# A change to a kernel

A Trainium2 kernel in raw Bass. Each change is traced through the code before it is run; then its result is given, and at the end why.

## The inputs

From the reference program:

~~~python
D_MODEL = 1024
BATCH = 1
SEQ = 1024
DEPTH = 1
CHUNK = 64
NORM_EPS = 1e-6
ROPE_THETA = 500000.0
HEAD_DIM = 64
ATT_HEADS = (D_MODEL // 2) // HEAD_DIM
ATT_KV_HEADS = ATT_HEADS // 4
Q_PER_KV = ATT_HEADS // ATT_KV_HEADS
ATT_ROT_DIM = HEAD_DIM // 4
IDX_HEADS = 8
IDX_DIM = 32
IDX_ROT_DIM = IDX_DIM // 4
TOPK_MAX = 256
Q_BLOCK = 128
ATT_WIDTH = ATT_HEADS * HEAD_DIM
MLSTM_HEAD_DIM = 128
MLSTM_HEADS = (D_MODEL // 2) // MLSTM_HEAD_DIM
MLSTM_WIDTH = MLSTM_HEADS * MLSTM_HEAD_DIM
CONV_WIDTH = 4
MIX_WIDTH = ATT_WIDTH + MLSTM_WIDTH
PROJ_SIZES = (
    ATT_WIDTH,
    ATT_KV_HEADS * HEAD_DIM,
    ATT_KV_HEADS * HEAD_DIM,
    IDX_HEADS * IDX_DIM,
    IDX_DIM,
    IDX_HEADS,
    MLSTM_WIDTH,
    MLSTM_WIDTH,
    MLSTM_WIDTH,
    MLSTM_HEADS,
    MLSTM_HEADS,
    MLSTM_WIDTH,
)
PROJ_WIDTH = sum(PROJ_SIZES)
N_EXPERTS = 32
TOP_K = 4
EXPERT_DIM = D_MODEL
SWIGLU_ALPHA = 1.702
SWIGLU_LIMIT = 7.0
EXPERT_BLOCK = 128
_drawn_inputs = setup_inputs
def setup_inputs(seed: int = 0) -> dict:
    key = jax.random.key(seed)
    ks = jax.random.split(key, 20)
    def nrm(k, shape, scale):
        return jax.random.normal(k, shape, jnp.float32) * scale
    return {
        'x': nrm(ks[0], (BATCH, SEQ, D_MODEL), 1.0),
        'mix_norm_w': 1.0 + nrm(ks[1], (DEPTH, D_MODEL), 0.02),
        'w_in': nrm(ks[2], (DEPTH, D_MODEL, PROJ_WIDTH), D_MODEL ** -0.5),
        'conv_w': nrm(ks[3], (DEPTH, CONV_WIDTH, 2 * MLSTM_WIDTH), CONV_WIDTH ** -0.5),
        'conv_b': nrm(ks[4], (DEPTH, 2 * MLSTM_WIDTH), 0.02),
        'igate_b': nrm(ks[5], (DEPTH, MLSTM_HEADS), 0.1),
        'fgate_b': 3.0 + nrm(ks[6], (DEPTH, MLSTM_HEADS), 0.5),
        'mlstm_norm_w': 1.0 + nrm(ks[7], (DEPTH, MLSTM_WIDTH), 0.02),
        'w_out': nrm(ks[8], (DEPTH, MIX_WIDTH, D_MODEL), MIX_WIDTH ** -0.5),
        'ffn_norm_w': 1.0 + nrm(ks[9], (DEPTH, D_MODEL), 0.02),
        'router_w': nrm(ks[10], (DEPTH, D_MODEL, N_EXPERTS), D_MODEL ** -0.5),
        'router_b': nrm(ks[11], (DEPTH, N_EXPERTS), 0.01),
        'w_gate_up': nrm(ks[12], (DEPTH, N_EXPERTS, D_MODEL, 2 * EXPERT_DIM), D_MODEL ** -0.5),
        'b_gate_up': nrm(ks[13], (DEPTH, N_EXPERTS, 2 * EXPERT_DIM), 0.02),
        'w_down': nrm(ks[14], (DEPTH, N_EXPERTS, EXPERT_DIM, D_MODEL), EXPERT_DIM ** -0.5),
        'b_down': nrm(ks[15], (DEPTH, N_EXPERTS, D_MODEL), 0.02),
        'final_norm_w': 1.0 + nrm(ks[16], (D_MODEL,), 0.02),
    }
def setup_inputs(seed=0):
    import zlib
    import numpy as np
    out = dict(_drawn_inputs(seed))
    spreads = {}
    factors = {'igate_b': 8.0, 'b_gate_up': 5.338, 'b_down': 6.181, 'final_norm_w': 2.856}
    for name, (base, spread) in spreads.items():
        noise = np.random.default_rng([zlib.crc32(name.encode()), seed]).standard_normal(out[name].shape)
        drawn = base * np.exp(spread * noise) if base else spread * noise
        out[name] = jnp.asarray(drawn.astype(out[name].dtype))
    for name, factor in factors.items():
        out[name] = (out[name] * factor).astype(out[name].dtype)
    return out
~~~

## The kernel

This version passes the check below. Parts that the changes do not touch are left out, as marked.

~~~python
from contextlib import ExitStack
import numpy as np
import concourse.bass as bass
from concourse import mybir
F32 = mybir.dt.float32
F32R = mybir.dt.float32r
I32 = mybir.dt.int32
U32 = mybir.dt.uint32
ALU = mybir.AluOpType
ACT = mybir.ActivationFunctionType
AX = mybir.AxisListType
P = 128
T = 1024
D = 1024
# ... lines 15 to 26 left out
E, TOP = 32, 4
# ... lines 28 to 33 left out
LARGE = 16
MAIN, OVER = P, P // 4
GROUPS = P // OVER
NLMAX = E
ROW_S, ROW_L, ROW_X = 0, LARGE, 2 * LARGE
ROW_O = ROW_X + NLMAX + 2
NROWS = ROW_O + LARGE + 2
# ... lines 41 to 113 left out
DEST_STEPS = 50
BE_STEPS = 10
# ... lines 116 to 118 left out
        self.eng, self.sem, self.n = eng, sem, 0
# ... lines 120 to 126 left out
class Semaphores:
    def __init__(self, sem):
# ... lines 129 to 131 left out
        self.ld_wn = sem("ld_wn")
# ... lines 133 to 175 left out
        self.st_mo0 = sem("st_mo0")
        self.st_mo1 = sem("st_mo1")
        self.a_lt = sem("a_lt")
        self.g_conv = sem("g_conv")
        self.a_silu = sem("a_silu")
        self.ld_mo0 = sem("ld_mo0")
        self.ld_mo1 = sem("ld_mo1")
        self.g_m1 = sem("g_m1")
        self.p_s1 = sem("p_s1")
        self.a_s1 = sem("a_s1")
        self.g_w = sem("g_w")
        self.p_nd = sem("p_nd")
        self.a_nd = sem("a_nd")
        self.a_dec = sem("a_dec")
        self.p_in = sem("p_in")
        self.a_in = sem("a_in")
        self.g_n = sem("g_n")
        self.p_up = sem("p_up")
        self.a_up = sem("a_up")
        self.g_st = sem("g_st")
        self.a_abs = sem("a_abs")
        self.g_h = sem("g_h")
        self.a_sq = sem("a_sq")
        self.g_rs = sem("g_rs")
        self.a_mt = sem("a_mt")
        self.a_hn = sem("a_hn")
        self.p_m3 = sem("p_m3")
        self.g_mix = sem("g_mix")
        self.p_s = sem("p_s")
        self.v_msk = sem("v_msk")
        self.v_nm = sem("v_nm")
        self.a_exp = sem("a_exp")
        self.p_pt = sem("p_pt")
        self.a_pt = sem("a_pt")
        self.p_pv = sem("p_pv")
        self.v_rs = sem("v_rs")
        self.v_arow = sem("v_arow")
        self.a_at = sem("a_at")
        self.a_qkhi = sem("a_qkhi")
        self.p_fold = sem("p_fold")
        self.v_qklo = sem("v_qklo")
        self.g_wolo = sem("g_wolo")
        self.ld_wo = sem("ld_wo")
        self.a_mxhi = sem("a_mxhi")
        self.v_mxlo = sem("v_mxlo")
        self.p_out = sem("p_out")
        self.v_x2 = sem("v_x2")
        self.st_x0 = sem("st_x0")
        self.st_x1 = sem("st_x1")
        self.v_h2 = sem("v_h2")
        self.st_h0 = sem("st_h0")
        self.st_h1 = sem("st_h1")
        self.p_h2t = sem("p_h2t")
        self.a_h2t = sem("a_h2t")
        self.p_lg = sem("p_lg")
        self.v_lg = sem("v_lg")
        self.ld_rw = sem("ld_rw")
        self.v_route = sem("v_route")
        self.a_gexp = sem("a_gexp")
        self.p_rank = sem("p_rank")
        self.v_dest = sem("v_dest")
        self.v_hot = sem("v_hot")
        self.st_be = sem("st_be")
        self.ld_bias = sem("ld_bias")
        self.a_bias = sem("a_bias")
        self.g_bias = sem("g_bias")
        self.v_be = sem("v_be")
        self.a_hot = sem("a_hot")
        self.v_idx = sem("v_idx")
        self.ld_g = [sem("ld_g%d" % k) for k in range(RING)]
        self.e_hi = sem("e_hi")
        self.e_lo = sem("e_lo")
        self.p_pc = sem("p_pc")
        self.e_sel = sem("e_sel")
        self.e_act = sem("e_act")
        self.e_sg = sem("e_sg")
        self.p_eat = sem("p_eat")
        self.e_ah = sem("e_ah")
        self.e_al = sem("e_al")
        self.e_y = sem("e_y")
        self.st_y = sem("st_y")
        self.g_cur = sem("g_cur")
        self.g_turn = sem("g_turn")
        self.ld_xg = sem("ld_xg")
        self.p_xt = sem("p_xt")
        self.e_xh = sem("e_xh")
        self.e_xl = sem("e_xl")
        self.ld_xo = sem("ld_xo")
        self.p_xo = sem("p_xo")
        self.e_yo = sem("e_yo")
        self.e_over = sem("e_over")
        self.e_xoh = sem("e_xoh")
        self.e_sgo = sem("e_sgo")
        self.p_ao = sem("p_ao")
        self.e_aoh = sem("e_aoh")
        self.st_yo = sem("st_yo")
        self.ld_x3 = [sem("ld_x3%d" % t) for t in range(2)]
        self.s_turn = sem("s_turn")
        self.st_o = sem("st_o")
def build(nc, I, out):
    def scratch(name, shape, dt):
        return nc.dram_tensor(name, shape, dt, kind="Internal").ap()
    with ExitStack() as ctx:
        base = nc.sbuf_base
        base += -base % 64
        limit = nc.sbuf_usable_end
        used = {}
        def at(name, offset, shape, dt=F32):
            n = 4 * int(np.prod(shape[1:]))
            assert base + offset + n <= limit, (name, offset, n, limit - base)
            used[name] = (offset, offset + n)
            return nc.alloc_sbuf_tensor_at(name, shape, dt, offset=base + offset)
        def sem(name):
            return ctx.enter_context(nc.semaphore(name))
        KB = 1024
        cst = at("cst", 0, [P, CW])
        small0 = 4 * CW + (-4 * CW) % 64
        cols = at("cols", small0, [P, COLS])
        o = small0 + 4 * COLS
        R0 = o
        def const(name, p0=0, p1=None, c0=0, c1=None):
            a, rows, w = CONST[name]
            return cst[p0:rows if p1 is None else p1, a + c0:a + (w if c1 is None else c1)]
        ident = const("ident")
        seen = cst[:, CONST["seen"][0]:CONST["seen"][0] + 2 * P]
        taken = [0]
# ... lines 302 to 411 left out
        F_ = R0
# ... lines 413 to 420 left out
        idxo = at("idxo", F_ + 99 * KB, [P, NROWS - ROW_O], I32)
        wgo = at("wgo", F_ + 99 * KB + 128, [P, NROWS - ROW_O])
        repo = at("repo", F_ + 99 * KB + 256, [P, NROWS - ROW_O])
        ath = at("ath", F_ + 100 * KB, [P, KC, P], F32R)
        atl = at("atl", F_ + 104 * KB, [P, KC, P], F32R)
        xg = at("xg", F_ + 112 * KB, [P, D])
# ... lines 427 to 439 left out
        wn3 = at("wn3", F_ + 175 * KB, [P, D])
        K0 = F_ + 180 * KB
        idx = at("idx", K0, [P, NROWS], I32)
# ... lines 443 to 445 left out
        bei = at("bei", K0 + 1536, [P, NROWS], I32)
# ... lines 447 to 451 left out
        gcur, gcuro, scur, scuro = [at(n_, K0 + 3840 + 32 * k_, [P, 1], I32) for k_, n_ in enumerate(
            ("gcur", "gcuro", "scur", "scuro"))]
# ... lines 454 to 478 left out
        h2_d = scratch("h2_d", (T + MAIN + OVER, D), F32)
        be_d = scratch("be_d", (NROWS, 1), I32)
        gu_w = I["w_gate_up"].rearrange("o e (c p) n -> (o e) p c n", p=P)
        dn_w = I["w_down"].rearrange("o e (c p) n -> (o e) p c n", p=P)
# ... lines 483 to 489 left out
        w_in = I["w_in"].rearrange("o (c p) n -> p (o c) n", p=P)
# ... lines 491 to 495 left out
        class Unit:
            def __init__(self, loop, a, b, kind):
                self.loop, self.a, self.b, self.kind = loop, a, b, kind
            def nth(self, per, k):
                return self.loop * (self.a * per) + (self.b * per + k)
# ... lines 501 to 507 left out
        XBANK = {"L": 6, "S": 2, "X": 2}
        XNEXT = {"L": 1, "S": 0, "X": 0}
        @block.sync
        def _(sp):
            for t in range(NT):
                if t >= XBUF:
                    sp.wait_ge(s.v_xn, t - XBUF + 1)
                sp.dma_start(xt[:, t % XBUF, :], I["x"][0, t * P:(t + 1) * P, :]).then_inc(ld_xt[t % XBUF], 16)
                if t == 0:
                    sp.dma_start(wnb[:], I["mix_norm_w"][0:1, :].to_broadcast([P, D])).then_inc(s.ld_wn, 16)
                if t == 1:
                    sp.dma_start(cst[:], I["c_const"]).then_inc(s.ld_const, 16)
# ... lines 520 to 523 left out
            sp.dma_start(igb[0:MH, :], I["igate_b"].rearrange("o h -> h o")).then_inc(s.ld_gate, 16)
            sp.dma_start(fgb[0:MH, :], I["fgate_b"].rearrange("o h -> h o")).then_inc(s.ld_gate, 16)
            sp.dma_start(carry[0:MH, :], I["c_carry"]).then_inc(s.ld_gate, 16)
            sp.dma_start(rope_i[:], I["c_rope_i"]).then_inc(s.ld_rope, 16)
            with nc.allow_non_contiguous_dma(reason="small columns"):
                for f in range(8):
                    for k in range(CONV):
                        sp.dma_start(convw[:, f, k:k + 1], I["conv_w"][0, k, f * P:(f + 1) * P].unsqueeze(1)).then_inc(s.ld_small, 16)
                    sp.dma_start(convb[:, f:f + 1], I["conv_b"][0, f * P:(f + 1) * P].unsqueeze(1)).then_inc(s.ld_small, 16)
                for h in range(MH):
                    sp.dma_start(mnw[:, h:h + 1], I["mlstm_norm_w"][0, h * P:(h + 1) * P].unsqueeze(1)).then_inc(s.ld_small, 16)
            for f in range(2, NFT):
# ... lines 536 to 538 left out
                if f == 5:
                    sp.wait_ge(s.a_relu, 48)
                    sp.wait_ge(s.p_is, 48)
                    sp.dma_start(rope_q[:], I["c_rope_q"]).then_inc(s.ld_rope, 16)
# ... lines 543 to 545 left out
            sp.wait_ge(st_mo[0], 32)
            sp.wait_ge(st_mo[1], 32)
            sp.wait_ge(s.p_ft, NFT)
            for c in range(NT):
                if c >= 2:
                    sp.wait_ge(s.g_mix, c - 1)
                sp.dma_start(m_o[:, c % 2, :, :], mo_d[:, :, c * P:(c + 1) * P].rearrange("h p t -> p h t")).then_inc(
                    (s.ld_mo0, s.ld_mo1)[c % 2], 16)
            sp.wait_ge(s.g_mix, NT)
            sp.wait_ge(s.p_up, NT)
            for c in range(KC):
                if c < 4:
                    for k in range(KVH):
                        sp.dma_start(wo_raw[c][HD * k:HD * k + HD, :],
                                     I["w_out"][0, HD * (4 * k + c):HD * (4 * k + c) + HD, :]).then_inc(s.ld_wo, 16)
                else:
                    sp.dma_start(wo_raw[c][:], I["w_out"][0, c * P:(c + 1) * P, :]).then_inc(s.ld_wo, 16)
            sp.wait_ge(s.a_at, NT)
            sp.dma_start(wn2[:], I["ffn_norm_w"][0:1, :].to_broadcast([P, D])).then_inc(s.ld_wn, 16)
            sp.dma_start(rw[:], I["router_w"].rearrange("o (c p) n -> p (o c) n", p=P)).then_inc(s.ld_rw, 16)
            sp.dma_start(rb[:], I["router_b"][0:1, :].to_broadcast([P, E])).then_inc(s.ld_rw, 16)
            for t in range(NT + 1):
                if t < NT:
                    if t >= 2:
                        sp.wait_ge(s.v_x2, t - 1)
                    sp.dma_start(xr[:, t % 2, :], I["x"][0, t * P:(t + 1) * P, :]).then_inc(ld_x[t % 2], 16)
                if t >= 1:
                    rows = slice((t - 1) * P, t * P)
                    sp.wait_ge(s.v_x2, t)
                    sp.dma_start(x2_d[rows, :], x2[:, (t - 1) % 2, :]).then_inc(st_x[(t - 1) % 2], 16)
                    sp.wait_ge(s.v_h2, t)
                    sp.dma_start(h2_d[rows, :], h2[:, (t - 1) % 2, :]).then_inc(st_h[(t - 1) % 2], 16)
            sp.dma_start(slots[:], I["c_slots"]).then_inc(s.ld_bias, 16)
            for h in range(2):
                rows = slice(E * h, E * h + E)
                sp.dma_start(braw[rows, 0:2 * D], I["b_gate_up"][0, :, :]).then_inc(s.ld_bias, 16)
                sp.dma_start(braw[rows, 2 * D:3 * D], I["b_down"][0, :, :]).then_inc(s.ld_bias, 16)
            sp.wait_ge(s.v_dest, SORTED_STEPS)
            sp.dma_start(be_d[0:E, :].rearrange("r o -> o r"), bei[0:1, 0:E]).then_inc(s.st_be, 16)
            sp.wait_ge(s.st_be, 16)
            def load(u, m, e):
                before = u.kind if m >= RING else {"L": "S", "S": "L", "X": "X"}[u.kind]
                if before == "L":
                    sp.wait_ge(s.p_pc, u.nth(PIECES, m + 1))
                else:
                    sp.wait_ge(s.e_lo, u.nth(PIECES, m + 1))
                slot = m % RING
                if m < 8:
                    c0, k0 = D * (m // 2 % 2) + 512 * (m // 4), 4 * (m % 2)
                    src = gu_w[bass.ds(e, 1), :, k0:k0 + 4, c0:c0 + 512].rearrange("o p c n -> (o p) c n")
                    sp.dma_start(gu_piece(e_raw, slot), src).then_inc(s.ld_g[slot], 16)
                else:
                    k0 = 2 * (m - 8)
                    src = dn_w[bass.ds(e, 1), :, k0:k0 + 2, :].rearrange("o p c n -> (o p) c n")
                    sp.dma_start(dn_piece(e_raw, slot), src).then_inc(s.ld_g[slot], 16)
            def loads(u, here, after, following):
                for m in range(3, PIECES):
                    load(u, m, here)
                for m in range(3):
                    load(Unit(u.loop, u.a, u.b + 1, after), m, following)
# ... lines 606 to 625 stand in the diff
                loads(Unit(j, 1, 2 * LARGE, "X"), ex, "X", en)
            last = Unit(nl, 1, 2 * LARGE, "X")
            sp.wait_ge(s.st_yo, 16 * LARGE + 16)
            for done, value in ((s.e_lo, last.nth(PIECES, RING + 2)), (s.e_hi, last.nth(PIECES, 3)),
                                (s.p_pc, last.nth(PIECES, RING)), (s.st_y, last.nth(16, 16))):
                sp.wait_ge(done, value)
                sp.sem_inc(s.s_turn, 1)
            for h in range(2):
                for t in range(NT // 2 * h, NT // 2 * (h + 1)):
                    sp.dma_start(x3[:, t, :], x2_d[t * P:(t + 1) * P, :]).then_inc(s.ld_x3[h], 16)
            for t in range(NT):
                sp.wait_ge(s.v_rcp, 2 * NT + 2 * t + 2)
                sp.dma_start(out[0, t * P:(t + 1) * P, :], ot[:, t, :]).then_inc(s.st_o, 16)
            sp.wait_ge(s.st_o, 16 * NT)
        landed = [sum(16 * len(fts[g]) for g in range(f % 2, f + 1, 2)) for f in range(NFT)]
        @block.gpsimd
        def _(gp):
            conv = Steps(gp, s.g_conv)
            def convolve(n):
                f, step = n // CONV_STEPS, n % CONV_STEPS
                if step == 0:
                    gp.wait_ge(s.a_ev, FT_MQK + f + 1)
                    if f >= 1:
                        gp.wait_ge(s.a_silu, f)
                    conv(nc.gpsimd.tensor_scalar(ctmp[:], mqk[:, f, 4:4 + T], convw[:, f, 3:4], convb[:, f:f + 1], ALU.mult, ALU.add))
                elif step % 2 == 1:
                    k = step // 2
                    conv(nc.gpsimd.tensor_scalar(cmul[:], mqk[:, f, 1 + k:1 + k + T], convw[:, f, k:k + 1], 1.0, ALU.mult, ALU.mult))
                    conv.done()
                else:
                    conv(nc.gpsimd.tensor_tensor(ctmp[:], ctmp[:], cmul[:], ALU.add))
                    conv.done()
            nc.gpsimd.memset(mss, 1.0).then_inc(s.g_stack, 1)
            for f in range(NFT):
                gp.wait_ge(s.a_whi, f + 1)
                if f >= 2:
                    gp.wait_ge(s.p_ft, f - 1)
                nc.gpsimd.tensor_tensor(w_lo[:, f % 2, :, :], w_raw[:, f % 2, :, :],
                                        w_hi[:, f % 2, :, :].bitcast(F32), ALU.subtract).then_inc(s.g_wlo, 1)
                if f == 3:
                    nc.gpsimd.memset(stack[:], 0.0).then_inc(s.g_stack, 1)
                if f == FT_MQK:
                    gp.wait_ge(s.v_score, 6 * 9)
                    gp.wait_ge(s.v_gate, 12)
                    gp.wait_ge(s.p_iwt, 1)
                    gp.wait_ge(s.p_mcol, 1)
                    nc.gpsimd.memset(mqk[:, :, 0:4], 0.0).then_inc(s.g_zero, 1)
                    gp.wait_ge(s.v_ra, 3)
                    nc.gpsimd.memset(mvtok[:, :, :, MD:MD + 1], 1.0).then_inc(s.g_zero, 1)
                if FT_Q + 2 <= f <= FT_K + 2:
                    j = f - 2 - FT_Q
                    ft = qt[:, j, :] if j < 4 else kt[:]
                    gp.wait_ge(s.ld_rope, 32)
                    gp.wait_ge(s.a_rq, j + 1)
                    nc.gpsimd.tensor_tensor(qtmp[:], qtmp[:], rope_q[:, 1, :], ALU.mult).then_inc(s.g_rq, 1)
                    nc.gpsimd.tensor_tensor(ft, ft, rope_q[:, 0, :], ALU.mult).then_inc(s.g_rq, 1)
                    gp.wait_ge(s.g_rq, 3 * j + 2)
                    nc.gpsimd.tensor_tensor(ft, ft, qtmp[:], ALU.add).then_inc(s.g_rq, 1)
                if f == FT_MQK + 2:
                    gp.wait_ge(s.g_rq, 15)
# ... lines 686 to 702 left out
            def m_quotient(c):
# ... lines 704 to 711 left out
                nc.gpsimd.tensor_tensor(m_h[:], m_n[:, :, 0:MD], mrd.unsqueeze(2).to_broadcast([P, MH, MD]), ALU.mult).then_inc(s.g_h, 1)
# ... lines 713 to 740 left out
                    m_sum(c)
                    m_state(c)
            gp.wait_ge(s.ld_wo, 16 * (KC + 4))
            for c in range(KC):
                nc.gpsimd.tensor_copy(wo_hi[:, c, :], wo_raw[c][:]).then_inc(s.g_wolo, 1)
                gp.wait_ge(s.g_wolo, 2 * c + 1)
                nc.gpsimd.tensor_tensor(wo_lo[c][:], wo_raw[c][:], wo_hi[:, c, :].bitcast(F32), ALU.subtract).then_inc(s.g_wolo, 1)
            nc.gpsimd.dma_start(x2_d[T:T + MAIN + OVER, :], I["x"][0, 0:MAIN + OVER, :]).then_inc(s.st_y, 16)
            nc.gpsimd.dma_start(h2_d[T:T + MAIN + OVER, :], I["x"][0, 0:MAIN + OVER, :]).then_inc(s.st_yo, 16)
            gp.wait_ge(s.g_wolo, 2 * KC)
            gp.wait_ge(s.p_lg, NT)
            nc.gpsimd.memset(bias[2 * E:P, :].bitcast(F32), 0.0).then_inc(s.g_bias, 1)
            gp.wait_ge(s.v_x2, NT)
            gp.wait_ge(s.g_bias, 1)
            nc.gpsimd.memset(fresh[:], 1.0).then_inc(s.g_bias, 1)
            gp.wait_ge(s.g_bias, 2)
            nc.gpsimd.memset(fresh[:, :, 0:1], 0.0).then_inc(s.g_bias, 1)
            gp.wait_ge(s.g_bias, 3)
            nc.gpsimd.tensor_tensor(earlier[:], const("before"), const("ones"), ALU.subtract).then_inc(s.g_bias, 1)
            gp.wait_ge(s.g_bias, 4)
            nc.gpsimd.tensor_copy(every[:], const("ones")).then_inc(s.g_bias, 1)
            for k in range(2):
                gp.wait_ge(st_x[k], 16 * NT // 2)
                gp.wait_ge(st_h[k], 16 * NT // 2)
            def gather(u, col, cur):
                gp.wait_ge(s.p_xt, u.nth(1, 0))
                gp.sem_inc(s.g_turn, 1)
                nc.gpsimd.tensor_copy(gcur[:], idx[:, bass.ds(col, 1)]).then_inc(s.g_cur, 1)
                gp.wait_ge(s.g_cur, cur)
                gp.sem_inc(s.g_turn, 1)
                nc.gpsimd.indirect_dma_start(xg[:], None, h2_d[:, :],
                                             bass.IndirectOffsetOnAxis(ap=gcur[:], axis=0)).then_inc(s.ld_xg, 16)
            def gather_over(v, col, cur):
                gp.wait_ge(s.p_xo, v.nth(1, 0))
                gp.sem_inc(s.g_turn, 1)
                nc.gpsimd.tensor_copy(gcuro[0:OVER, :], idx[0:OVER, bass.ds(col, 1)]).then_inc(s.g_cur, 1)
                gp.wait_ge(s.g_cur, cur)
                gp.sem_inc(s.g_turn, 1)
                nc.gpsimd.indirect_dma_start(xgo[0:OVER, :], None, h2_d[:, :],
                                             bass.IndirectOffsetOnAxis(ap=gcuro[0:OVER, :], axis=0)).then_inc(s.ld_xo, 16)
            def scatter(u, col, cur):
                gp.wait_ge(s.st_y, u.nth(16, 16))
                gp.sem_inc(s.g_turn, 1)
                nc.gpsimd.tensor_copy(scur[:], idx[:, bass.ds(col, 1)]).then_inc(s.g_cur, 1)
                gp.wait_ge(s.g_cur, cur)
                gp.wait_ge(s.e_y, u.nth(1, 2))
                gp.sem_inc(s.g_turn, 1)
                nc.gpsimd.indirect_dma_start(x2_d[:, :], bass.IndirectOffsetOnAxis(ap=scur[:], axis=0),
                                             ym[:], None, compute_op=ALU.add).then_inc(s.st_y, 16)
            x2_quarters = x2_d.rearrange("r (b n) -> (r b) n", b=GROUPS)
            def scatter_over(u, v, col, cur):
                gp.wait_ge(s.st_yo, v.nth(16, 16))
                gp.sem_inc(s.g_turn, 1)
                nc.gpsimd.tensor_copy(scuro[:], idxo[:, bass.ds(col, 1)]).then_inc(s.g_cur, 1)
                gp.wait_ge(s.g_cur, cur)
                gp.wait_ge(s.e_yo, v.nth(1, 2))
                gp.wait_ge(s.st_y, u.nth(16, 32))
                gp.sem_inc(s.g_turn, 1)
                nc.gpsimd.indirect_dma_start(x2_quarters, bass.IndirectOffsetOnAxis(ap=scuro[:], axis=0),
                                             yo[:], None, compute_op=ALU.add).then_inc(s.st_yo, 16)
            gp.wait_ge(s.v_dest, DEST_STEPS)
# ... lines 802 to 815 stand in the diff
                gather(Unit(i, 2, 2, "S"), i + ROW_L + 1, i * 6 + 4)
                gather_over(Unit(i, 1, 1, "S"), i + ROW_O + 1, i * 6 + 5)
                scatter(large, i + ROW_L, i * 6 + 6)
                scatter_over(large, Unit(i, 1, 0, "L"), i, i * 6 + 7)
                gather(Unit(i, 2, 3, "L"), i + ROW_S + 1, i * 6 + 8)
                gp.wait_ge(s.st_yo, Unit(i, 1, 0, "L").nth(16, 32))
                scatter(small, i + ROW_S, i * 6 + 9)
            gp.wait_ge(s.ld_xg, 16 * (2 * LARGE + 2))
            with gp.Fori(0, nl) as j:
                gather(Unit(j, 1, 2 * LARGE + 1, "X"), j + ROW_X + 1, j * 2 + 6 * LARGE + 4)
                scatter(Unit(j, 1, 2 * LARGE, "X"), j + ROW_X, j * 2 + 6 * LARGE + 5)
            last = Unit(nl, 1, 2 * LARGE, "X")
            gp.wait_ge(s.ld_xo, 16 * LARGE + 16)
            gp.wait_ge(s.ld_xg, last.nth(16, 32))
        @block.scalar
        def _(act):
            act.wait_ge(s.g_stack, 1)
            nc.scalar.activation(rstd[:, 0:MH], mss, ACT.Sqrt, bias=EPS, scale=1.0 / D)
            def ht_hi_of(t):
                act.wait_ge(s.p_ht, t + 1)
                nc.scalar.activation(ht_hi[:, :, t * P:(t + 1) * P],
                                     pair(2 * (t % 2)).rearrange("p (c n) -> p c n", c=KC), ACT.Copy).then_inc(s.a_hthi, 1)
            def hi(f):
                act.wait_ge(ld_w[f % 2], landed[f])
                if f >= 2:
                    act.wait_ge(s.p_ft, f - 1)
                nc.scalar.activation(w_hi[:, f % 2, :, :], w_raw[:, f % 2, :, :], ACT.Copy).then_inc(s.a_whi, 1)
            for t in range(NT):
                act.wait_ge(ld_xt[t % XBUF], 16 * (t // XBUF + 1))
                if t >= XBUF:
                    act.wait_ge(s.p_ht, t - XBUF + 1)
                nc.scalar.activation(xn[:, t % XBUF, :], xt[:, t % XBUF, :], ACT.Square, accum_out=ss[:, t:t + 1]).then_inc(s.a_square, 1)
                act.wait_ge(s.a_square, t + 1)
                nc.scalar.activation(rstd[:, t:t + 1], ss[:, t:t + 1], ACT.Sqrt, bias=EPS, scale=1.0 / D).then_inc(s.a_root, 1)
                if t >= 1:
                    ht_hi_of(t - 1)
                if t in (4, 6):
                    hi(t // 2 - 2)
            ht_hi_of(NT - 1)
            def evacuate(f):
                act.wait_ge(s.p_ft, f + 1)
                src = pair(4 + 2 * (f % 2))
                if f < FT_IK:
                    nc.scalar.activation(iqt[:, f, :], src, ACT.Copy).then_inc(s.a_ev, 1)
                elif f == FT_IK:
                    nc.scalar.activation(ikt[:], src, ACT.Copy).then_inc(s.a_ev, 1)
                elif f == FT_SMALL:
                    nc.scalar.activation(iwt[0:IH, :], src[64:64 + IH, :], ACT.Copy, scale=1.0 / 16.0).then_inc(s.a_ev, 1)
                elif f < FT_K:
                    nc.scalar.activation(qt[:, f - FT_Q, :], src, ACT.Copy).then_inc(s.a_ev, 1)
                elif f == FT_K:
                    nc.scalar.activation(kt[:], src, ACT.Copy).then_inc(s.a_ev, 1)
                elif f == FT_V or FT_MV <= f < FT_MO:
                    if f == FT_V:
                        act.wait_ge(s.g_rq, 15)
                    else:
                        act.wait_ge(s.p_vt, 1 if f < FT_MV + 2 else f - FT_MV)
                    nc.scalar.activation(vtmp[:, f % 2, :], src, ACT.Copy).then_inc(s.a_ev, 1)
                elif f < FT_MV:
                    if f == FT_MQK:
# ... lines 876 to 1111 left out
            def hi(u, m):
                if m >= PIECES:
                    u, m = Unit(u.loop, u.a, u.b + 1, u.kind), m - PIECES
# ... lines 1115 to 1137 left out
            def y_out(u, col):
                act.wait_ge(s.p_pc, u.nth(PIECES, PIECES + RING))
                act.wait_ge(s.st_y, u.nth(16, 16))
                nc.scalar.activation(ym[:], pair(4), ACT.Copy, scale=wgate[:, bass.ds(col, 1)]).then_inc(s.e_y, 1)
            def yo_out(u, v, col):
                act.wait_ge(s.p_pc, u.nth(PIECES, PIECES + RING))
                act.wait_ge(s.st_yo, v.nth(16, 16))
                nc.scalar.activation(yo[:], ps[:, 2, 0:D // GROUPS], ACT.Copy, scale=wgo[:, bass.ds(col, 1)]).then_inc(s.e_yo, 1)
            nl = act.value_load(nbi[0:1, 0:1], min_val=1, max_val=NLMAX)
# ... lines 1147 to 1150 left out
            first = Unit(0, 2, 0, "L")
# ... lines 1152 to 1155 left out
            xo_hi(Unit(0, 1, 0, "L"))
            def act_large(i):
                u, v = Unit(i, 2, 0, "L"), Unit(i, 1, 0, "L")
# ... lines 1159 to 1179 left out
                y_out(u, i + ROW_L)
                yo_out(u, v, i)
            def act_small(u, col, v):
# ... lines 1183 to 1188 left out
                if u.kind == "S":
# ... lines 1190 to 1204 left out
            with act.Fori(0, LARGE) as i:
                act_large(i)
                act_small(Unit(i, 2, 1, "S"), i + ROW_S, Unit(i, 1, 1, "S"))
            with act.Fori(0, nl) as j:
                act_small(Unit(j, 1, 2 * LARGE, "X"), j + ROW_X, None)
# ... lines 1210 to 1219 left out
        def _(pe):
# ... lines 1221 to 1484 left out
            pe.wait_ge(s.v_dest, CHOSEN_STEPS)
            nc.tensor.matmul(ps[:, 7, 0:NT * E], earlier[:], chosen[:].rearrange("p e t -> p t e"), start=True, stop=False,
                             skip_group_check=True)
            pe.wait_ge(s.v_dest, CHOSEN_STEPS + 1)
# ... lines 1489 to 1498 left out
            pe.wait_ge(s.v_dest, DEST_STEPS)
            nl = pe.value_load(nbi[0:1, 0:1], min_val=1, max_val=NLMAX)
# ... lines 1501 to 1507 left out
            def x_transposes(bank):
                for k in range(KC):
                    m = nc.tensor.transpose(pair(bank)[:, k * P:(k + 1) * P], xg[:, k * P:(k + 1) * P], ident)
# ... lines 1511 to 1530 left out
            def gu_step(u, v, p):
                j, g, half, buf = p // 4, p // 2 % 2, p % 2, 1 if u.kind == "S" else 0
# ... lines 1533 to 1539 left out
                if u.kind == "L" and half == 0:
# ... lines 1541 to 1556 left out
            def a_transposes(u, v, j):
# ... lines 1558 to 1561 left out
                if u.kind == "L":
                    pe.wait_ge(s.e_over, v.nth(8, 8 + 4 * j + 4))
                    nc.tensor.transpose(ps[:, 7, P * j:P * j + P], ao[:], ident).then_inc(s.p_ao, 1)
            def dn_step(u, v, p):
# ... lines 1566 to 1571 left out
                if u.kind == "L" and q % 2 == 0:
# ... lines 1573 to 1593 left out
            def unit(u, v):
                for p in range(8):
                    gu_step(u, v, p)
                    if u.kind == "L" and p == 2:
                        pe.wait_ge(s.ld_xg, u.nth(16, 32))
                        x_transposes(6)
                    if u.kind == "S" and p == 4:
                        pe.wait_ge(s.e_yo, Unit(v.loop, 1, 0, "L").nth(1, 2))
                        pe.wait_ge(s.ld_xg, u.nth(16, 32))
# ... lines 1603 to 1605 left out
                    if p == 5:
                        if u.kind == "L":
                            pe.wait_ge(s.e_xl, u.nth(1, 2))
                        a_transposes(u, v, 0)
                for p in range(8, PIECES):
                    dn_step(u, v, p)
                    if u.kind == "X" and p == 8:
                        pe.wait_ge(s.ld_xg, u.nth(16, 48))
                        x_transposes(2)
            pe.wait_ge(s.v_idx, 2)
            pe.wait_ge(s.v_be, BE_STEPS)
            pe.wait_ge(s.a_bias, 2)
            pe.wait_ge(s.g_bias, 5)
            pe.wait_ge(s.ld_xg, 16)
# ... lines 1620 to 1622 left out
            with pe.Fori(0, LARGE) as i:
                unit(Unit(i, 2, 0, "L"), Unit(i, 1, 0, "L"))
                unit(Unit(i, 2, 1, "S"), Unit(i, 1, 1, "S"))
            with pe.Fori(0, nl) as j:
                unit(Unit(j, 1, 2 * LARGE, "X"), None)
        @block.vector
        def _(dve):
            dve.wait_ge(s.ld_wn, 16)
# ... lines 1631 to 1703 left out
            gate(nc.vector.tensor_tensor(chunks(stack[32:32 + MH, :]), chunks(row_t[heads, :]),
                                         row_b[heads, 0:NT].unsqueeze(2).to_broadcast([MH, NT, P]), ALU.add))
            gate(nc.vector.tensor_tensor(chunks(stack[64:64 + MH, :]), chunks(stack[0:MH, :]),
                                         chunks(row_t[heads, :])[:, :, P - 1:P].to_broadcast([MH, NT, P]), ALU.add))
# ... lines 1708 to 1794 left out
            dve.wait_ge(s.ld_wn, 32)
# ... lines 1796 to 1807 left out
            r(nc.vector.tensor_tensor(gates, best[:, :, 0:TOP], best[:, :, 0:1].to_broadcast([P, NT, TOP]), ALU.subtract))
            r(nc.vector.tensor_copy(bestf, besti))
            r.done()
            r(nc.vector.tensor_tensor(oneh[:], const("experts").unsqueeze(1).unsqueeze(1).to_broadcast([P, TOP, NT, E]),
                                      bestf[:, :, 0:TOP].rearrange("p t k -> p k t").unsqueeze(3).to_broadcast([P, TOP, NT, E]),
# ... lines 1813 to 1815 left out
            d = Steps(dve, s.v_dest)
# ... lines 1817 to 1830 left out
            d(nc.vector.tensor_tensor(gates, gates, gsum.unsqueeze(2).to_broadcast([P, NT, TOP]), ALU.mult))
# ... lines 1832 to 1835 left out
            d(nc.vector.tensor_tensor(cmp[:, 0:E, :], skey[:].unsqueeze(1).to_broadcast([P, E, E]),
                                      skey[:].unsqueeze(2).to_broadcast([P, E, E]), ALU.is_gt))
# ... lines 1838 to 1847 left out
            d(nc.vector.tensor_scalar(bei[:, 0:E], order[:], -1.0, None, ALU.mult))
            d.done()
            d(nc.vector.tensor_scalar(bei[:, 0:E], bei[:, 0:E], E - 1, None, ALU.bitwise_and))
            assert d.n == SORTED_STEPS, d.n
            d(nc.vector.tensor_scalar(islarge[:], srank[:], float(LARGE), None, ALU.is_ge))
# ... lines 1853 to 1855 left out
            d(nc.vector.tensor_scalar(offb[:], srank[:], float(MAIN), float(MAIN * (ROW_O - LARGE - 1)), ALU.mult, ALU.add))
# ... lines 1857 to 1859 left out
            d(nc.vector.tensor_tensor(stepc[:], over[:].unsqueeze(2).to_broadcast([P, E, CAPT]),
                                      const("steps").unsqueeze(1).to_broadcast([P, E, CAPT]), ALU.is_gt))
# ... lines 1862 to 1869 left out
            d(nc.vector.tensor_scalar(offc[:], offc[:], float(MAIN), float(MAIN * ROW_X), ALU.mult, ALU.add))
# ... lines 1871 to 1880 left out
            def each(a):
                return a[:].unsqueeze(1).to_broadcast([P, NT, E])
# ... lines 1883 to 1894 left out
            d(nc.vector.tensor_tensor(oneh[:], oneh[:], place[:].unsqueeze(1).to_broadcast([P, TOP, NT, E]), ALU.mult))
# ... lines 1896 to 1908 left out
            d(nc.vector.tensor_tensor(val[:], slots[:, 1 + MAIN:1 + MAIN + NT].unsqueeze(2).to_broadcast([P, NT, TOP]), posf[:], ALU.subtract))
            d.done()
            assert d.n == DEST_STEPS, d.n
# ... lines 1912 to 1914 left out
            for q in range(QUARTERS):
# ... lines 1916 to 1921 left out
                hot(nc.vector.tensor_tensor(one_s, slots[:, 1:1 + MAIN].unsqueeze(1).to_broadcast([P, n, MAIN]),
                                            pos_.unsqueeze(2).to_broadcast([P, n, MAIN]), ALU.is_equal))
                hot(nc.vector.tensor_tensor(one_r, slots[:, 1:1 + NROWS].unsqueeze(1).to_broadcast([P, n, NROWS]),
                                            row_.unsqueeze(2).to_broadcast([P, n, NROWS]), ALU.is_equal))
                hot.done()
                hot(nc.vector.tensor_tensor(half[:, at_:at_ + n, 0, :], one_r, val_.unsqueeze(2).to_broadcast([P, n, NROWS]), ALU.mult))
            b = Steps(dve, s.v_be)
            b(nc.vector.tensor_copy(bef[:, 0:E], bei[:, 0:E]))
# ... lines 1930 to 1932 left out
            b(nc.vector.tensor_scalar(sel[:], const("ones"), selcol[:, ROW_L:ROW_L + 1], None, ALU.mult))
            b(nc.vector.tensor_scalar(selo[:], const("ones", c1=OVER), selcol[:, ROW_L:ROW_L + 1], None, ALU.mult))
# ... lines 1935 to 1937 left out
            nc.vector.tensor_scalar(idx[:], ps[:, 6, 0:NROWS], slots[:, 0:1], None, ALU.add).then_inc(s.v_idx, 1)
            nc.vector.tensor_copy(wgate[:], ps[:, 6, NROWS:2 * NROWS]).then_inc(s.v_idx, 1)
            for b_ in range(GROUPS):
                rows = slice(OVER * b_, OVER * b_ + OVER)
                nc.vector.tensor_copy(repo[rows, :], ps[0:OVER, 6, ROW_O:NROWS])
                m = nc.vector.tensor_copy(wgo[rows, :], ps[0:OVER, 6, NROWS + ROW_O:2 * NROWS])
            m.then_inc(s.v_idx, 1)
            dve.wait_ge(s.v_idx, 3)
            nc.vector.tensor_scalar(idxo[:], repo[:], float(GROUPS), slots[:, 1 + MAIN + NT:2 + MAIN + NT], ALU.mult, ALU.add).then_inc(s.v_idx, 1)
            b(nc.vector.tensor_tensor(cmp[:], bend.unsqueeze(1).to_broadcast([P, NLMAX + 2, E]),
                                      const("units").unsqueeze(2).to_broadcast([P, NLMAX + 2, E]), ALU.is_le))
            b.done()
            b(nc.vector.tensor_reduce(bef[:, ROW_X:ROW_O], cmp[:], AX.X, ALU.add))
            b.done()
            b(nc.vector.tensor_scalar(bef[:, ROW_X:ROW_O], bef[:, ROW_X:ROW_O], float(E - 1), None, ALU.min))
            b.done()
            b(nc.vector.tensor_copy(bei[:, ROW_X:ROW_O], bef[:, ROW_X:ROW_O]))
            b(nc.vector.tensor_scalar(selcol[:, ROW_X:ROW_O], bef[:, ROW_X:ROW_O], const("rowe"), None, ALU.is_equal))
            assert b.n == BE_STEPS, b.n
            b.done()
            dve.sem_inc(s.e_sel, 1)
            def lo(u, m):
                if m >= PIECES:
                    u, m = Unit(u.loop, u.a, u.b + 1, u.kind), m - PIECES
# ... lines 1962 to 1997 left out
            def choose(u, col, both):
                dve.wait_ge(s.p_pc, u.nth(PIECES, 9 + RING))
                c = nc.vector.tensor_scalar(sel[:], const("ones"), selcol[:, bass.ds(col, 1)], None, ALU.mult)
                if both:
                    c = nc.vector.tensor_scalar(selo[:], const("ones", c1=OVER), selcol[:, bass.ds(col, 1)], None, ALU.mult)
                c.then_inc(s.e_sel, 1)
            nl = dve.value_load(nbi[0:1, 0:1], min_val=1, max_val=NLMAX)
            dve.sem_inc(s.e_act, 8)
            dve.sem_inc(s.e_over, 8)
            dve.wait_ge(s.e_act, 8)
            dve.wait_ge(s.e_over, 8)
            first = Unit(0, 2, 0, "L")
            lo(first, 0)
            lo(first, 1)
            dve.wait_ge(s.e_xh, 1)
            nc.vector.tensor_tensor(xl[:, 0, :, :], pair(2).rearrange("p (k n) -> p k n", k=KC), xh[:, 0, :, :].bitcast(F32),
                                    ALU.subtract).then_inc(s.e_xl, 1)
            def dve_large(i):
                u, v = Unit(i, 2, 0, "L"), Unit(i, 1, 0, "L")
                lo(u, 2)
                lo(u, 3)
                g_out(u, 0)
                go_out(u, v, 0)
                lo(u, 4)
                x_lo(u)
                lo(u, 5)
                a_out(u, 0)
                ao_out(u, v, 0)
                lo(u, 6)
                lo(u, 7)
                at_lo(u, 0)
                g_out(u, 1)
                go_out(u, v, 1)
                lo(u, 8)
                lo(u, 9)
                a_out(u, 1)
                ao_out(u, v, 1)
                lo(u, 10)
                at_lo(u, 1)
                lo(u, 11)
                choose(u, i + ROW_S, False)
                lo(u, 12)
                lo(u, 13)
            def dve_small(u, following):
                lo(u, 2)
                lo(u, 3)
                g_out(u, 0)
                lo(u, 4)
                lo(u, 5)
                a_out(u, 0)
                lo(u, 6)
                if u.kind == "S":
                    x_lo(u)
                lo(u, 7)
                at_lo(u, 0)
                g_out(u, 1)
                lo(u, 8)
                lo(u, 9)
                a_out(u, 1)
                lo(u, 10)
                if u.kind == "X":
                    x_lo(u)
                at_lo(u, 1)
                lo(u, 11)
                choose(u, following, u.kind == "S")
                lo(u, 12)
                lo(u, 13)
            with dve.Fori(0, LARGE) as i:
                dve_large(i)
                dve_small(Unit(i, 2, 1, "S"), i + ROW_L + 1)
            with dve.Fori(0, nl) as j:
                dve_small(Unit(j, 1, 2 * LARGE, "X"), j + ROW_X + 1)
            dve.wait_ge(s.ld_wn, 48)
            for t in range(NT):
                dve.wait_ge(s.a_root, 2 * NT + t + 1)
                nc.vector.reciprocal(rinv[:, t:t + 1], rstd[:, t:t + 1]).then_inc(s.v_rcp, 1)
                dve.wait_ge(s.v_rcp, 2 * NT + 2 * t + 1)
                nc.vector.scalar_tensor_tensor(out=ot[:, t, :], in0=x3[:, t, :], scalar=rinv[:, t:t + 1],
                                               in1=wn3[:], op0=ALU.mult, op1=ALU.mult).then_inc(s.v_rcp, 1)
        bctx.close()
_INS = ['x', 'mix_norm_w', 'w_in', 'conv_w', 'conv_b', 'igate_b', 'fgate_b', 'mlstm_norm_w', 'w_out', 'ffn_norm_w',
        'router_w', 'router_b', 'w_gate_up', 'b_gate_up', 'w_down', 'b_down', 'final_norm_w']
def kernel(**inputs):
    import numpy as _np
    import concourse.bacc as _bacc
    from concourse import mybir as _mybir
    from concourse.bass_utils import run_bass_kernel_spmd as _run
    nc = _bacc.Bacc("TRN2", target_bir_lowering=False, num_devices=1)
    held = {name: _np.ascontiguousarray(inputs[name]) for name in _INS}
    held["c_const"], held["c_carry"], held["c_slots"] = CONST_ARRAY, CARRY, unused_slots()
    held["c_rope_q"], held["c_rope_i"] = rope_tables(HD, HD // 4), rope_tables(ID, ID // 4)
    arrays = {f"in_{name}_dram": a for name, a in held.items()}
    I = {name: nc.dram_tensor(f"in_{name}_dram", a.shape, _mybir.dt.from_np(a.dtype), kind="ExternalInput").ap()
         for name, a in held.items()}
    out = nc.dram_tensor("out_0_dram", (1, T, D), F32, kind="ExternalOutput").ap()
    build(nc, I, out)
    r = _run(nc, [arrays], core_ids=[0])
    return r.results[0]["out_0_dram"]
~~~

## The check

Each version is built for the chip and then run in the instruction-level simulator with its race detector on. The run must end, and the outputs must be finite and agree with the reference within bounds. A version can fail by a data race, a semaphore race, a deadlock, NaN or inf, wrong values, a read of memory that it has not written, or a refusal by the build. The simulator fills memory that was never written with NaN and refuses most reads of bytes that still belong to an earlier tile.

## Change 1, to the kernel above

~~~diff
--- before.py
+++ after.py
@@ -606,20 +606,18 @@
             e0 = sp.value_load(be_d[ROW_L:ROW_L + 1, 0:1], min_val=0, max_val=E - 1)
             for m in range(3):
                 load(Unit(0, 2, 0, "L"), m, e0)
-            sp.wait_ge(s.v_be, BE_STEPS)
-            sp.dma_start(be_d[ROW_X:ROW_O, :].rearrange("r o -> o r"), bei[0:1, ROW_X:ROW_O]).then_inc(s.st_be, 16)
-            sp.dma_start(wn3[:], I["final_norm_w"].rearrange("(o n) -> o n", o=1).to_broadcast([P, D])).then_inc(s.ld_wn, 16)
+            with sp.Fori(0, LARGE) as i:
+                el = sp.value_load(be_d[bass.ds(i + ROW_L, 1), 0:1], min_val=0, max_val=E - 1)
+                es = sp.value_load(be_d[bass.ds(i + ROW_S, 1), 0:1], min_val=0, max_val=E - 1)
+                loads(Unit(i, 2, 0, "L"), el, "S", es)
+                sp.wait_ge(s.st_be, 32)
+                en = sp.value_load(be_d[bass.ds(i + ROW_L + 1, 1), 0:1], min_val=0, max_val=E - 1)
+                loads(Unit(i, 2, 1, "S"), es, "L", en)
             for k in range(2):
                 sp.wait_ge(st_x[k], 16 * NT // 2)
                 sp.wait_ge(st_h[k], 16 * NT // 2)
-            sp.wait_ge(s.st_be, 32)
+            sp.wait_ge(s.v_dest, DEST_STEPS)
             nl = sp.value_load(nbi[0:1, 0:1], min_val=1, max_val=NLMAX)
-            with sp.Fori(0, LARGE) as i:
-                el = sp.value_load(be_d[bass.ds(i + ROW_L, 1), 0:1], min_val=0, max_val=E - 1)
-                es = sp.value_load(be_d[bass.ds(i + ROW_S, 1), 0:1], min_val=0, max_val=E - 1)
-                en = sp.value_load(be_d[bass.ds(i + ROW_L + 1, 1), 0:1], min_val=0, max_val=E - 1)
-                loads(Unit(i, 2, 0, "L"), el, "S", es)
-                loads(Unit(i, 2, 1, "S"), es, "L", en)
             with sp.Fori(0, nl) as j:
                 ex = sp.value_load(be_d[bass.ds(j + ROW_X, 1), 0:1], min_val=0, max_val=E - 1)
                 en = sp.value_load(be_d[bass.ds(j + ROW_X + 1, 1), 0:1], min_val=0, max_val=E - 1)
@@ -802,14 +800,19 @@
             nl = gp.value_load(nbi[0:1, 0:1], min_val=1, max_val=NLMAX)
             gp.wait_ge(s.st_y, 16)
             gp.wait_ge(s.st_yo, 16)
+            gp.wait_ge(s.v_idx, 1)
+            nc.gpsimd.tensor_copy(gcur[:], idx[:, ROW_L:ROW_L + 1]).then_inc(s.g_cur, 1)
+            gp.wait_ge(s.g_cur, 1)
+            nc.gpsimd.indirect_dma_start(xg[:], None, h2_d[:, :],
+                                         bass.IndirectOffsetOnAxis(ap=gcur[:], axis=0)).then_inc(s.ld_xg, 16)
             gp.wait_ge(s.v_idx, 4)
-            nc.gpsimd.tensor_copy(gcur[:], idx[:, ROW_L:ROW_L + 1]).then_inc(s.g_cur, 1)
             nc.gpsimd.tensor_copy(gcuro[0:OVER, :], idx[0:OVER, ROW_O:ROW_O + 1]).then_inc(s.g_cur, 1)
             gp.wait_ge(s.g_cur, 2)
-            nc.gpsimd.indirect_dma_start(xg[:], None, h2_d[:, :],
-                                         bass.IndirectOffsetOnAxis(ap=gcur[:], axis=0)).then_inc(s.ld_xg, 16)
             nc.gpsimd.indirect_dma_start(xgo[0:OVER, :], None, h2_d[:, :],
                                          bass.IndirectOffsetOnAxis(ap=gcuro[0:OVER, :], axis=0)).then_inc(s.ld_xo, 16)
+            gp.wait_ge(s.v_be, BE_STEPS)
+            gp.dma_start(be_d[ROW_X:ROW_O, :].rearrange("r o -> o r"), bei[0:1, ROW_X:ROW_O]).then_inc(s.st_be, 16)
+            gp.dma_start(wn3[:], I["final_norm_w"].rearrange("(o n) -> o n", o=1).to_broadcast([P, D])).then_inc(s.ld_wn, 16)
             gather(Unit(0, 2, 1, "L"), ROW_S, 3)
             with gp.Fori(0, LARGE) as i:
                 large, small = Unit(i, 2, 0, "L"), Unit(i, 2, 1, "S")
~~~

### Trace

1. Hunks in order.
 - SP, removed: `wait_ge(s.v_be, BE_STEPS)`, the store of `bei[0:1, ROW_X:ROW_O]` into `be_d` (+16 on `st_be`) and the `wn3` load (+16 on `ld_wn`).
 - SP, moved: the LARGE loop now precedes the `st_x`/`st_h` waits and the `nl` load. `wait_ge(s.st_be, 32)` sits inside it before `en`. `wait_ge(s.v_dest, DEST_STEPS)` now guards `nl`.
 - GpSimd: the first `xg` gather follows `v_idx` 1 instead of 4, and `gcuro` and the `xgo` gather still follow `v_idx` 4. The `be_d` tail store and the `wn3` load follow, after `v_be` BE_STEPS.

2. SP table reads. ROW_S=0, ROW_L=16, ROW_X=32, ROW_O=66, E=32. At i=0 the loop reads rows 16, 0, 17; at i=7 rows 23, 7, 24; at i=15 rows 31, 15 and then 32. Row 32 is the only one from the second store. `wait_ge(s.st_be, 32)` stands before `en`, and 32 is the sum of both stores, so both have landed. The X loop reads from row 32 upward, also after that wait.

3. The early reads. `e0` reads row 16, and i=0 reads rows 16 and 0 before the wait for 32. Their only guard is `sp.wait_ge(s.st_be, 16)`. Can anything other than the first store bring `st_be` to 16? Before, SP issued the second store itself after passing that wait, so only the first store's increments existed. Now GpSimd issues it.

4. What orders the GpSimd store after SP's wait? GpSimd waits on `v_dest` DEST_STEPS, `st_y` 16, `st_yo` 16, `v_idx` 1, `g_cur`, `v_idx` 4, `g_cur` 2 and `v_be` BE_STEPS. It never waits on `st_be`. `st_y` and `st_yo` come from its own DMAs. `v_dest`, `v_idx` and `v_be` are VectorE counts. The first store is issued at `v_dest` SORTED_STEPS. The printed VectorE steps from there to `b.n == BE_STEPS` contain no `st_be` wait and use no weight piece: `lo(first, 0)` comes later. The printed PE waits before `v_idx` show `v_dest` only. ScalarE's one-hot part and some PE and VectorE lines are left out, so no edge is read into them.

5. Consequence. The two DMAs go through different issuing engines, both add to `st_be`, and neither waits for the other. The Trainium skill's DMA page says a DMA reaches its 16 by separate increments from engines that finish independently, and that two in-flight DMAs sharing one semaphore let a wait pass before the first has landed. Here 16 may be a mix, for example 12 from the first and 4 from the second. Being issued much later in practice is not an ordering.

6. `ld_wn` also gets an increment from a second engine. Its first two loads come from SP. VectorE passes `wait_ge(s.ld_wn, 32)` long before finishing `v_be`, and GpSimd waits for `v_be` before adding the third 16. The waits for 16 and 32 therefore precede it, and 48 needs all three. That one is ordered.

7. The earlier `xg` gather. `idx` is written by the instruction that raises `v_idx` to 1. `gcur` is copied and `g_cur` 1 awaited before the DMA reads it. `h2_d` rows are covered by the `st_h` waits and `st_yo` 16 earlier on GpSimd. Totals stay 2 for `g_cur` before `gather(..., 3)`, and `ld_xg` and `ld_xo` get 16 each. `bei` columns 32 to 65 are complete at `v_be` 10, before their store.

8. Does the moved LARGE loop overwrite live bytes? Later pieces wait on `p_pc` or `e_lo` counts; the seeds, RING and the placement of `e_raw` are left out. With RING 3, piece 3 needs `p_pc` 4, thus PE work after its own `v_be` wait. A larger ring cannot be decided from the printed lines.

9. Could a cycle form? SP needs `st_be` 32 from GpSimd, GpSimd needs `v_be` from VectorE, and those VectorE steps use no expert weights. The store precedes `gather(..., 3)`, so it does not depend on later unit progress. SP's `nl` read follows DEST_STEPS, when `nbi` is already read by the other engines. No cycle is visible.

10. Weighing. Values, space and progress look sound. The fault is `sp.wait_ge(s.st_be, 16)`, which the unordered increments of GpSimd's store can also meet. It exists regardless of timing, and the stale read of `be_d` would be its follow-on. A semaphore race report is the forecast; the remaining doubt is an ordering edge in the lines left out.

Verdict before the run: it fails with a semaphore race (chance of passing: 14 in 100).

### Result

The version failed with a semaphore race.

~~~text
SemaphoreRace: Pool (I-1433) increments semaphore 209:st_be from 16 to 32 and is not ordered after SP (I-435)'s wait for it >= 16, which can be met by SP (I-432) (incremented it to 16) and also by this update: on hardware the wait may pass after either.
~~~

## Trying a fix

Steps 3 to 5 found it: Pool (I-1433) is GpSimd's `bei` store, SP (I-435) is `sp.wait_ge(s.st_be, 16)`, and SP (I-432) is the first store. The repair must order Pool's increment after that first 16; a GpSimd wait supplies this.

~~~diff
--- before.py
+++ after.py
@@ -812,4 +812,5 @@
                                          bass.IndirectOffsetOnAxis(ap=gcuro[0:OVER, :], axis=0)).then_inc(s.ld_xo, 16)
             gp.wait_ge(s.v_be, BE_STEPS)
+            gp.wait_ge(s.st_be, 16)
             gp.dma_start(be_d[ROW_X:ROW_O, :].rearrange("r o -> o r"), bei[0:1, ROW_X:ROW_O]).then_inc(s.st_be, 16)
             gp.dma_start(wn3[:], I["final_norm_w"].rearrange("(o n) -> o n", o=1).to_broadcast([P, D])).then_inc(s.ld_wn, 16)
~~~

With the new wait, Pool's 16 is issued only after all 16 counts of SP's first store, so it cannot help meet SP's wait for 16. The total stays 32. SP issues the first store after `v_dest` SORTED_STEPS without needing GpSimd's later work, so no cycle forms. `ld_wn` is already ordered. The remaining doubt is a fault the first one hid, in the earlier loads or the early `xg` gather, where memory placement is left out. Chance of passing: 85 in 100.

The patched version stopped with an error in the simulator.

~~~text
RuntimeError: Attempt to update semaphore #209 st_be in software dma but it must start at 0 and instead its value is 16
~~~

### A second try, on top of the first

The first try cured the race, and a second fault that it hid now shows. The message says that a software DMA may update `st_be` only if the semaphore starts at 0, and it stands at 16. Change 1 moved the `bei` store to GpSimd, whose DMAs are software-generated; SP's first store has by then raised `st_be` to 16, which the added wait makes certain. The `wn3` load has the same slip: SP's two loads leave `ld_wn` at 32 before it. A repair has to give GpSimd's two DMAs a semaphore that no other engine touches. One new semaphore, `st_tail`, serves both: SP before `en` and VectorE before the final norm each wait for 32, the full sum. The added wait is then needless.

~~~diff
--- before.py
+++ after.py
@@ -237,4 +237,5 @@
         self.v_hot = sem("v_hot")
         self.st_be = sem("st_be")
+        self.st_tail = sem("st_tail")
         self.ld_bias = sem("ld_bias")
         self.a_bias = sem("a_bias")
@@ -611,5 +612,5 @@
                 es = sp.value_load(be_d[bass.ds(i + ROW_S, 1), 0:1], min_val=0, max_val=E - 1)
                 loads(Unit(i, 2, 0, "L"), el, "S", es)
-                sp.wait_ge(s.st_be, 32)
+                sp.wait_ge(s.st_tail, 32)
                 en = sp.value_load(be_d[bass.ds(i + ROW_L + 1, 1), 0:1], min_val=0, max_val=E - 1)
                 loads(Unit(i, 2, 1, "S"), es, "L", en)
@@ -812,7 +813,6 @@
                                          bass.IndirectOffsetOnAxis(ap=gcuro[0:OVER, :], axis=0)).then_inc(s.ld_xo, 16)
             gp.wait_ge(s.v_be, BE_STEPS)
-            gp.wait_ge(s.st_be, 16)
-            gp.dma_start(be_d[ROW_X:ROW_O, :].rearrange("r o -> o r"), bei[0:1, ROW_X:ROW_O]).then_inc(s.st_be, 16)
-            gp.dma_start(wn3[:], I["final_norm_w"].rearrange("(o n) -> o n", o=1).to_broadcast([P, D])).then_inc(s.ld_wn, 16)
+            gp.dma_start(be_d[ROW_X:ROW_O, :].rearrange("r o -> o r"), bei[0:1, ROW_X:ROW_O]).then_inc(s.st_tail, 16)
+            gp.dma_start(wn3[:], I["final_norm_w"].rearrange("(o n) -> o n", o=1).to_broadcast([P, D])).then_inc(s.st_tail, 16)
             gather(Unit(0, 2, 1, "L"), ROW_S, 3)
             with gp.Fori(0, LARGE) as i:
@@ -2072,5 +2072,5 @@
             with dve.Fori(0, nl) as j:
                 dve_small(Unit(j, 1, 2 * LARGE, "X"), j + ROW_X + 1)
-            dve.wait_ge(s.ld_wn, 48)
+            dve.wait_ge(s.st_tail, 32)
             for t in range(NT):
                 dve.wait_ge(s.a_root, 2 * NT + t + 1)
~~~

`st_tail` starts at 0 and only GpSimd raises it, so the software DMA rule holds. Both waits ask for 32, the total, so no partial mix can pass them. `st_be` now ends at 16 from SP alone and `ld_wn` at 32. GpSimd's two DMAs need no later unit, so no cycle forms. One more semaphore must fit in 256, and `st_be` already has number 209. A left-out use of the old counts or an overlap under the early loads remains possible. Chance of passing: 82 in 100.

The patched version passed the check.

The run confirms that the patched version builds and passes; it was not run on a chip. It cures both faults: GpSimd's two DMAs have a semaphore of their own, and both waits ask for its full sum. SP's wait before `en` now also covers the `wn3` load, which SP does not read. The `ld_wn` slip was inferred and no run tested it alone. Both tries state their repair too strictly: ordering Pool's increment after SP's wait would also have ended the race, and SP and VectorE do wait on `st_tail`, which has to hold 0 at its first software DMA.

## Why change 1 failed

The first rule comes from the settled behaviour of a wait for at least a count: an increment that it did not count is safe when ordered after the wait, or after the increments that it counted. GpSimd's printed waits gave neither order. In the passing kernel SP issued the second store itself, after passing the wait for 16, so its own program order protected it.

The second rule comes from the second message: a semaphore that a software DMA updates must start at 0. The Trainium skill's DMA page likewise asks for a dedicated semaphore that is 0 at its first DMA use. Before the change both DMAs were issued by SP, so this rule did not touch `st_be` or `ld_wn`.

On a chip, the Trainium skill's DMA page says that two DMAs in flight on one semaphore can let a wait pass before the first has landed. The `value_load` of `e0` could then read a stale expert number. The second store is issued only after many VectorE steps, so whether a chip would ever show this is unclear (not run).

The trace in hindsight. The forecast of the trace was right. Steps 3 to 5 decided it and hold. The result confirms that no hidden edge orders the Pool increment after SP's wait, the doubt left in steps 4 and 10. Step 8 rested on the unprinted value of RING and on unprinted seeds; the patched version keeps the moved LARGE loop and passes, which settles it for the simulator only. Step 6 is right about the order on `ld_wn`, but order was not enough: the trace never asked whether a DMA issued from GpSimd may start on a semaphore that already holds a count. Step 10 therefore named one fault where there were two.

To carry over. When a DMA moves to another issuing engine but keeps its semaphore, check every lower wait on that semaphore: the new increment must be ordered after that wait or after the increments it counts. If the new issuer is GpSimd, the semaphore must also hold 0 at its first software DMA; one kept for GpSimd's DMAs alone meets this.
